# A change to a kernel

A Trainium2 kernel in raw Bass. Each change is traced through the code before it is run; then its result is given, and at the end why.

## The inputs

From the reference program:

~~~python
D_MODEL = 1024
BATCH = 1
SEQ = 512
DEPTH = 2
DEC_BATCH = 8
DEC_SEQ = 8
PAST_LEN = 4096
PAGE_SIZE = 128
N_AB = (DEPTH + 1) // 2
N_C = DEPTH // 2
D_A = D_MODEL // 2
POOL_WINDOWS = (2, 4, 8, 16)
N_POOL_GROUPS = len(POOL_WINDOWS)
POOL_GROUP = D_A // N_POOL_GROUPS
POOL_BUF = max(POOL_WINDOWS) - 1
D_B = D_MODEL // 2
CONV_K = 31
CONV_BUF = CONV_K - 1
D_C = D_MODEL
H_C = 8
CHUNK = 128
D_FF = 2816
FFN_K = 3
FFN_BUF = FFN_K - 1
EPS = 1e-6
kernel_name = "pool_conv_sgu_hybrid_step"
_drawn_inputs = setup_inputs
def setup_inputs(seed: int = 0) -> dict:
    key = jax.random.key(seed)
    ks = jax.random.split(key, 32)
    f32 = jnp.float32
    def nrm(k, shape, scale):
        return jax.random.normal(k, shape, f32) * scale
    return {
        "x_prompt": nrm(ks[0], (BATCH, SEQ, D_MODEL), 1.0),
        "x_sample": nrm(ks[1], (DEC_BATCH, DEC_SEQ, D_MODEL), 1.0),
        "state_pool": nrm(ks[2], (N_AB, DEC_BATCH, POOL_BUF, D_A), 1.0),
        "state_conv": nrm(ks[3], (N_AB, DEC_BATCH, CONV_BUF, D_B), 0.5),
        "state_ffn": nrm(ks[4], (DEPTH, DEC_BATCH, FFN_BUF, 2 * D_FF), 1.0),
        "mix_norm": 1.0 + nrm(ks[5], (DEPTH, D_MODEL), 0.02),
        "w_in_ab": nrm(ks[6], (N_AB, D_MODEL, D_A + 2 * D_B), D_MODEL ** -0.5),
        "pool_w": nrm(ks[7], (N_AB, N_POOL_GROUPS, POOL_GROUP, POOL_GROUP), POOL_GROUP ** -0.5),
        "pool_scale": 0.5 + nrm(ks[8], (N_AB, D_A), 0.05),
        "conv_w": nrm(ks[9], (N_AB, CONV_K, D_B), CONV_K ** -0.5),
        "conv_b": nrm(ks[10], (N_AB, D_B), 0.02),
        "conv_norm_g": 1.0 + nrm(ks[11], (N_AB, D_B), 0.02),
        "conv_norm_b": nrm(ks[12], (N_AB, D_B), 0.02),
        "w_out_ab": nrm(ks[13], (N_AB, D_A + D_B, D_MODEL), (D_A + D_B) ** -0.5),
        "w_in_c": nrm(ks[14], (N_C, D_MODEL, 2 * D_C), D_MODEL ** -0.5),
        "sgu_norm_g": 1.0 + nrm(ks[15], (N_C, D_C), 0.02),
        "sgu_norm_b": nrm(ks[16], (N_C, D_C), 0.02),
        "sgu_w": nrm(ks[17], (N_C, H_C, CHUNK, CHUNK), 0.5 * CHUNK ** -0.5),
        "sgu_bias": 1.0 + nrm(ks[18], (N_C, H_C, CHUNK), 0.1),
        "w_out_c": nrm(ks[19], (N_C, D_C, D_MODEL), D_C ** -0.5),
        "ffn_norm": 1.0 + nrm(ks[20], (DEPTH, D_MODEL), 0.02),
        "w_up": nrm(ks[21], (DEPTH, D_MODEL, 2 * D_FF), D_MODEL ** -0.5),
        "ffn_conv_w": nrm(ks[22], (DEPTH, FFN_K, 2 * D_FF), FFN_K ** -0.5),
        "ffn_conv_b": nrm(ks[23], (DEPTH, 2 * D_FF), 0.02),
        "w_down": nrm(ks[24], (DEPTH, D_FF, D_MODEL), D_FF ** -0.5),
        "final_norm": 1.0 + nrm(ks[25], (D_MODEL,), 0.02),
    }
def setup_inputs(seed=0):
    import zlib
    import numpy as np
    out = dict(_drawn_inputs(seed))
    spreads = {}
    factors = {'conv_b': 3.019,
     'conv_norm_g': 5.11,
     'conv_norm_b': 6.106,
     'sgu_norm_g': 23.207,
     'sgu_norm_b': 23.243,
     'ffn_conv_b': 3.2,
     'final_norm': 22.058,
     'pool_scale': 4.872,
     'ffn_norm': 2.768,
     'sgu_bias': 3.212}
    for name, (base, spread) in spreads.items():
        noise = np.random.default_rng([zlib.crc32(name.encode()), seed]).standard_normal(out[name].shape)
        drawn = base * np.exp(spread * noise) if base else spread * noise
        out[name] = __import__('jax').numpy.asarray(drawn.astype(out[name].dtype))
    for name, factor in factors.items():
        out[name] = (out[name] * factor).astype(out[name].dtype)
    return out
~~~

## The kernel

This version passes the check below. Parts that the changes do not touch are left out, as marked.

~~~python
from contextlib import ExitStack
import concourse.bass as bass
from concourse import mybir
F32 = mybir.dt.float32
F32R = mybir.dt.float32r
ALU = mybir.AluOpType
ACT = mybir.ActivationFunctionType
P = 128
PSUM_BANK = 512
WINDOWS = (2, 4, 8, 16)
def hybrid_trunk(nc, x_prompt, x_sample, state_pool, state_conv, state_ffn, mix_norm, w_in_ab, pool_w,
                 pool_scale, conv_w, conv_b, conv_norm_g, conv_norm_b, w_out_ab, w_in_c, sgu_norm_g,
# ... lines 13 to 18 left out
    T = PR + SM
    HALF = T // 2
    KD = D // P
    DH = D // 2
    KH = DH // P
    DF = w_down.shape[1]
    KF = DF // P
    GROUPS = ((0, 8), (8, 8), (16, KF - 16))
# ... lines 27 to 38 left out
    U_OUT0 = U_IN0 + N_IN0
    U_FFN0 = U_OUT0 + 2 * KD
    N_FFN = 2 * KF + len(GROUPS) * KD
# ... lines 42 to 46 left out
    U_GROUP = [sum(2 * n + KD for _, n in GROUPS[:g]) for g in range(len(GROUPS))]
    POOL_ORDER = tuple(reversed(range(KH)))
# ... lines 49 to 53 left out
    for g, u in zip(POOL_ORDER, POOL_UNIT):
        IN0[u] = g
    assert KH == 4 and not any(u % 4 for u in (U_OUT0, U_FFN0, U_IN1, U_OUT1, U_FFN1, *U_GROUP))
    def tiles_of(u):
        if U_OUT0 <= u < U_FFN0:
            return KH
        for f in U_FFN:
            for b, (_, n) in zip(U_GROUP, GROUPS):
# ... lines 62 to 66 left out
    X_FINAL = (None, U_OUT0 + KD, U_IN1 - KD, U_OUT1, N_UNITS - KD)
# ... lines 68 to 91 left out
    with ExitStack() as ctx:
        def sb(name, shape, dt=F32):
            return ctx.enter_context(nc.sbuf_tensor(name, shape, dt))
        def sem(name):
            return ctx.enter_context(nc.semaphore(name))
        ctx.enter_context(nc.allow_non_contiguous_dma(reason="small state rows"))
        X = sb("residual", [P, KD, T])
        xh = sb("x_hi", [P, KD, T], F32R)
        xl = sb("x_lo", [P, KD, T], F32R)
        hh = sb("h_hi", [P, KD, T], F32R)
        hl = sb("h_lo", [P, KD, T], F32R)
        w_raw = [sb(f"w_raw{s}", [P, KD * P]) for s in range(2)]
        w_hi = [sb(f"w_hi{s}", [P, KD * P], F32R) for s in range(4)]
        w_lo = [sb(f"w_lo{s}", [P, KD * P], F32R) for s in range(4)]
        par = sb("params", [P, NPAR])
        state_T = sb("ffn_state_T", [P, 2, NS * FB, 2 * KF])
        ident = sb("ident", [P, P])
        ones = sb("ones", [P, P])
        rstd = sb("rstd", [P, T])
        sq = sb("squares", [P, 2, T])
# ... lines 112 to 117 stand in the diff
        ARENA = 14800
        arena = sb("arena", [P, ARENA])
        diag = sq[:, :, :].rearrange("p a t -> p (a t)")[:, 0:RT * P].rearrange("p (r c) -> p r c", r=RT)
        def cut(start, *dims):
            n = 1
            for d in dims:
                n *= d
            assert start + n <= ARENA, (start, n)
            v = arena[:, start:start + n]
            if len(dims) == 2:
                v = v.rearrange("p (a b) -> p a b", a=dims[0])
            return v
        x_rows = cut(0, RT, D)
        conv_o = cut(0, KH, T)
        ag = cut(KH * T, 4, T)
        X1 = RT * D
        par_rows = cut(X1, 6, P)
        pool_rows = cut(X1 + 6 * P, DH)
# ... lines 136 to 138 left out
        d_t = [cut(D0, T), cut(D0 + T, T), sq[:, 0, :], sq[:, 1, :]]
# ... lines 140 to 145 left out
        new_x = sqacc[:, 0:KH * SM].rearrange("p (a b) -> p a b", a=KH)
        new_glu = sqacc[:, KH * SM:2 * KH * SM].rearrange("p (a b) -> p a b", a=KH)
# ... lines 148 to 177 left out
        const_ready, ident_ready, corr_ready = sem("const_ready"), sem("ident_ready"), sem("corr_ready")
# ... lines 179 to 181 left out
        sq_ready, sq_added = sem("sq_ready"), sem("sq_added")
        var_mm, std_ready, rinv_ready, diag_ready = sem("var_mm"), sem("std_ready"), sem("rinv_ready"), sem("diag_ready")
# ... lines 184 to 191 left out
        ya_read, ya_hi, ya_ready = sem("ya_read"), sem("ya_hi"), sem("ya_ready")
        mean_mm, cent_ready = sem("mean_mm"), sem("cent_ready")
# ... lines 194 to 208 left out
        xg_ready, y_T, yrow_ready, y_scaled, st_y = sem("xg_ready"), sem("y_T"), sem("yrow_ready"), sem("y_scaled"), sem("st_y")
# ... lines 210 to 216 left out
        def _(sp):
# ... lines 218 to 253 left out
            load_rows(U_OUT0, KD, w_out_ab[0, 0:DH])
            load_rows(U_OUT0 + KD, 4, w_out_ab[0, DH:D])
# ... lines 256 to 259 left out
            load_rows(U_OUT0 + KD + 4, 4, w_out_ab[0, DH:D], 4)
            for layer in range(2):
# ... lines 262 to 265 left out
                for (t0, n), ub in zip(GROUPS, U_GROUP):
# ... lines 267 to 284 left out
        def _(pe):
            def products(q, k, r_at, nk, rh, rl, first, final):
                for n, (w, r) in enumerate(((w_hi, rh), (w_hi, rl), (w_lo, rh))):
                    for half in range(2):
                        last = nc.tensor.matmul(PS[:, 2 * (q % 2) + half, 0:HALF], w[q][:, k * P:(k + 1) * P],
                                                r[:, r_at, half * HALF:(half + 1) * HALF],
                                                start=(first and n == 0), stop=(final and n == 2))
# ... lines 292 to 296 left out
            def unit(q, u, nk, rh, rl, ready=None, base=0, middle=None, r0=0, order=None):
                weights(u)
                order = order or range(nk)
                for at, k in enumerate(order):
                    if ready is not None:
                        pe.wait_ge(ready, base + at + 1)
                    last = products(q, k, r0 + k, nk, rh, rl, at == 0, at == nk - 1)
                    if middle is not None and at == nk // 2:
                        middle()
                last.then_inc(unit_done, 1)
# ... lines 307 to 316 left out
            def row_sums(src, first=True, final=True):
                for r in range(RT):
                    lo = r * P if r < CH else T - P
                    last = nc.tensor.matmul(PS[:, S0, r:r + 1], src[:, lo:lo + P], ones[:, 0:1],
                                            start=(first and r == 0), stop=(final and r == RT - 1),
                                            skip_group_check=True)
                return last
            def spread(r):
                pe.wait_ge(diag_ready, r + 1)
                nc.tensor.matmul(PS[:, M0, 0:PR], ones[:, :], diag[:, 0:CH, :], start=True, stop=True)
                nc.tensor.matmul(PS[:, M1, 0:SM], ones[:, :], diag[:, CH, P - SM:P], start=True, stop=True)\
                    .then_inc(bc_mm, 1)
            def norm_sums(n, r):
                pe.wait_ge(sq_added, (KD - 1) * (n + 1))
                row_sums(sqacc).then_inc(var_mm, 1)
# ... lines 332 to 337 left out
                for r in range(CH):
                    nc.tensor.transpose(PS[:, b, r * P:(r + 1) * P], x_rows[:, r, k * P:(k + 1) * P], ident[:, :])
                nc.tensor.transpose(PS[:, b + 1, 0:SM], x_rows[0:SM, CH, k * P:(k + 1) * P], ident[0:SM, 0:SM])\
                    .then_inc(xT, 1)
            def first_products(k):
                for q in range(2):
                    if k == 0:
                        weights(q)
                    pe.wait_ge(xl_ready, k + 1)
                    last = products(q, k, k, KD, xh, xl, k == 0, k == KD - 1)
                    if k == KD - 1:
                        last.then_inc(unit_done, 1)
            pe.wait_ge(ident_ready, 1)
            pe.wait_ge(ld_mix, 16)
            nc.tensor.transpose(PS[:, 0, 0:2 * KD], par_rows[0:2 * KD, 0, :], ident[0:2 * KD, 0:2 * KD]).then_inc(p0_T, 1)
            pe.wait_ge(ld_xs, 16)
            for k in range(KD):
# ... lines 355 to 367 stand in the diff
            for c in range(KH):
# ... lines 369 to 374 stand in the diff
                last = nc.tensor.transpose(PS[:, S0, at:at + n], par_rows[0:n, b, :], ident[0:n, 0:n])
                at += n
            last.then_inc(setup_T, 1)
            pe.wait_ge(ld_cs, 32)
            pe.wait_ge(rstd_ready, 1)
            pe.wait_ge(p0_ready, 2)
            for b in range(2):
                for c in range(KH):
                    last = nc.tensor.transpose(PS[:, M0 + b, c * 4 * CB:(c + 1) * 4 * CB],
                                               conv_rows[0:4 * CB, b, c * P:(c + 1) * P],
                                               ident[0:4 * CB, 0:4 * CB])
                last.then_inc(setup_T, 1)
            def conv_taps(c):
                pe.wait_ge(glu_ready, 2 * c + 2)
                if c:
                    pe.wait_ge(conv_whole, c)
                for n in range(PE_TAPS):
# ... lines 392 to 399 left out
            def pool_map(n):
# ... lines 401 to 406 left out
                for half in range(2):
                    last = nc.tensor.matmul(PS[:, M0 + half, 0:HALF], poolw[:, POOL_ORDER[n], :],
# ... lines 409 to 411 left out
                for half in range(2):
                    last = nc.tensor.matmul(PS[:, M0 + half, 0:HALF], ones[:, :],
                                            conv_o[:, c, half * HALF:(half + 1) * HALF],
                                            start=(c == 0), stop=(c == KH - 1))
                return last
            def in_units(*us):
                for u in us:
                    unit(u % 4, U_IN0 + u, KD, xh, xl)
            in_units(2, 3)
            conv_taps(0)
            in_units(4, 5, 6)
            conv_taps(1)
            in_units(7, 8, 9)
            pool_map(0)
            in_units(10)
            pool_map(1)
            in_units(11)
# ... lines 429 to 452 stand in the diff
            pe.wait_ge(new_packed, KH)
            for g in range(KH):
                last = nc.tensor.transpose(PS[0:SM, M1, g * P:(g + 1) * P], new_x[:, g, :], ident[:, :])
            last.then_inc(so_T, 1)
            ya_unit(7)
            def yb_unit(m):
                unit(m % 4, U_OUT0 + KD + m, KH, hh, hl, h_lo_ready if m == 0 else None, 0, r0=KH)
            yb_unit(0)
            pe.wait_ge(so_rows, 2)
            for c in range(KH):
                nc.tensor.transpose(PS[0:CB, M0, c * P:(c + 1) * P], glu[:, c, PR:PR + CB], ident[:, :])
            pe.wait_ge(new_packed, KH + 1)
            for c in range(KH):
                last = nc.tensor.transpose(PS[0:SM, M1, c * P:(c + 1) * P], new_glu[:, c, :], ident[:, :])
            last.then_inc(so_T, 1)
            for m in range(1, 6):
                yb_unit(m)
# ... lines 470 to 478 left out
            def plain_units(u0, nk, rh, rl, n):
                with pe.Fori(0, n // 4) as i:
                    for q in range(4):
                        unit(q, i * 4 + (u0 + q), nk, rh, rl)
            def ffn(layer):
                n = 2 * layer + 1
                r = (2, 5)[layer]
                for g, ((t0, nt), ub) in enumerate(zip(GROUPS, U_GROUP)):
                    u0 = U_FFN[layer] + ub
                    last_group = g == len(GROUPS) - 1
                    if g == 0:
                        unit(0, u0, KD, xh, xl, xl_ready, KD * n)
                        norm_sums(n, r)
                        def middle():
# ... lines 493 to 496 left out
                            spread(r)
                        unit(1, u0 + 1, KD, xh, xl, middle=middle)
                        unit(2, u0 + 2, KD, xh, xl)
                        unit(3, u0 + 3, KD, xh, xl)
                        plain_units(u0 + 4, KD, xh, xl, 2 * nt - 4)
                    else:
                        plain_units(u0, KD, xh, xl, 2 * nt)
                    ud = u0 + 2 * nt
                    two_units(ud, nt, hh, hl, h_lo_ready, H_FFN[layer] + t0)
# ... lines 506 to 515 left out
                    if not last_group or layer == 0:
                        unit(2, ud + 2, nt, hh, hl)
                        unit(3, ud + 3, nt, hh, hl)
                        for q in range(4):
                            unit(q, ud + 4 + q, nt, hh, hl)
            def out_rows(j, m):
                pe.wait_ge(xg_ready, m + 1)
                if isinstance(m, int) and m == 0:
                    pe.wait_ge(stash_rows_ready, 4)
                else:
                    pe.wait_ge(yrow_ready, m * 2)
                for r in range(CH):
                    nc.tensor.transpose(PS[:, M0, r * P:(r + 1) * P], xg[:, j, r * P:(r + 1) * P], ident[:, :])
                nc.tensor.transpose(PS[:, M1, 0:P], xg[:, j, T - P:T], ident[:, :]).then_inc(y_T, 1)
            ffn(0)
            unit(0, U_IN1, KD, xh, xl, xl_ready, KD * 2)
            norm_sums(2, 3)
            def middle1():
                pe.wait_ge(stash_rows_ready, 2)
                spread(3)
            unit(1, U_IN1 + 1, KD, xh, xl, middle=middle1)
# ... lines 537 to 542 left out
            unit(2, U_IN1 + 2, KD, xh, xl)
            unit(3, U_IN1 + 3, KD, xh, xl)
# ... lines 545 to 567 left out
            def v_mean():
                pe.wait_ge(vsum, KD - 1)
                for half in range(2):
                    last = nc.tensor.matmul(PS[:, S0 + half, 0:HALF], ones[:, :],
                                            sq[:, 0, half * HALF:(half + 1) * HALF], start=True, stop=True)
                last.then_inc(mean_mm, 1)
            def v_var():
                pe.wait_ge(vsq_added, KD - 1)
                pe.wait_ge(cent_ready, KH + KD)
                row_sums(sqacc).then_inc(var_mm, 1)
            def turn_and_gate(m):
                if m < KD:
                    v_turn(m)
                if m > 0:
                    gate(m - 1)
            uu = U_IN1 + KD
            unit(0, uu, KD, xh, xl, middle=v_mean)
            unit(1, uu + 1, KD, xh, xl)
            unit(2, uu + 2, KD, xh, xl, middle=v_var)
            spread(4)
            for m in range(3, KD):
                unit(m % 4, uu + m, KD, xh, xl, middle=lambda: turn_and_gate(2 * (m - 3)))
                if m < KD - 1:
                    turn_and_gate(2 * (m - 3) + 1)
            two_units(U_OUT1, KD, hh, hl, h_lo_ready, H_MIX[1])
            unit(2, U_OUT1 + 2, KD, hh, hl)
            unit(3, U_OUT1 + 3, KD, hh, hl)
            plain_units(U_OUT1 + 4, KD, hh, hl, KD - 4)
            ffn(1)
# ... lines 597 to 607 stand in the diff
            act.dma_start(x_rows[0:SM, CH, :], xs_rows).then_inc(ld_xs, 16)
            def split(slot, u, pair, nk):
                act.wait_ge(raw_ready[slot % 2], (pair + 1) * 16)
                if not isinstance(u, int) or u >= 4:
                    act.wait_ge(unit_done, u - 3)
                nc.scalar.activation(w_hi[slot][:, 0:nk * P], w_raw[slot % 2][:, 0:nk * P], ACT.Copy).then_inc(hi_ready, 1)
            def split_n(u):
                if u < N_UNITS:
                    split(u % 4, u, u // 2, tiles_of(u))
            def norm_in(n, m, r, gname, gi):
                gain_hi(n, m, gname, gi)
                square(n, m, r)
            def gain_hi(n, m, gname, gi):
                act.wait_ge(*((x_ready, m + 1) if n == 0 else (acc_free, X_FINAL[n] + m + 1)))
                nc.scalar.activation(xh[:, m, :], X[:, m, :], ACT.Identity, bias=0.0,
                                     scale=pcol(gname, gi)).then_inc(xh_ready, 1)
            def square(n, m, r):
                if m == 0:
                    if r:
                        act.wait_ge(var_mm, r)
                        act.wait_ge(bc_mm, r)
                elif m >= 3:
                    act.wait_ge(sq_added, (KD - 1) * n + m - 2)
                dst = sqacc[:, :] if m == 0 else sq[:, m % 2, :]
                nc.scalar.activation(dst, X[:, m, :], ACT.Square).then_inc(sq_ready, 1)
            def root(r, width):
                act.wait_ge(var_mm, r + 1)
                nc.scalar.activation(std[:, :], PS[:, S0, 0:RT], ACT.Sqrt, bias=eps[:, 0:1],
                                     scale=1.0 / width).then_inc(std_ready, 1)
            def take_rstd(r, dst):
# ... lines 638 to 643 stand in the diff
            for m in range(KD):
                act.wait_ge(xT, m + 1)
                nc.scalar.activation(X[:, m, PR:T], PS[:, S0 + 2 * (m % 2) + 1, 0:SM], ACT.Copy).then_inc(xs_ready, 1)
                act.wait_ge(xs_ready, m + 1)
                gain_hi(0, m, "mix_norm", m)
                if m < 2:
                    split_n(m)
                square(0, m, 0)
            split_n(2)
            root(0, D)
            take_rstd(0, rstd)
            nc.scalar.activation(par[:, 2 * KD:NP0], PS[:, M1, P + 2 * KD:P + NP0], ACT.Copy).then_inc(p0_ready, 1)
            split_n(3)
            act.wait_ge(setup_T, 2)
            nc.scalar.activation(par[:, NP0:NPAR], PS[:, S0, 0:NPAR - NP0], ACT.Copy).then_inc(setup_ready, 1)
            for c in range(KH):
                last = nc.scalar.activation(
# ... lines 661 to 695 left out
            def pool_hi(n):
                g = POOL_ORDER[n]
# ... lines 698 to 701 left out
                nc.scalar.activation(hh[:, g, :], d_t[n], ACT.Copy).then_inc(ya_hi, 1)
# ... lines 703 to 709 left out
                    products(0)
                if u == 4:
                    diagonals(1)
                if u == 5:
                    products(1)
                if u == 7:
                    sigmoid(2)
                if u == 8:
                    diagonals(2)
                if u == 9:
                    products(2)
                if u == 10:
                    pool_hi(0)
            pool_hi(1)
            sigmoid(3)
            split_n(U_OUT0 + 3)
            diagonals(3)
# ... lines 727 to 732 stand in the diff
                act.dma_start(dst, dst_rows[0:n, :]).then_inc(st_out, 16)
            def conv_square(c):
                act.wait_ge(cent_ready, c + 1)
                if c == 0:
                    act.wait_ge(ya_ready, KH)
                nc.scalar.activation(d_t[c], conv_o[:, c, :], ACT.Square).then_inc(csq_ready, 1)
            for m in range(1, KD):
                split_n(U_OUT0 + m + 3)
                if m == 4:
                    for c in range(KH):
# ... lines 743 to 748 stand in the diff
                        act.wait_ge(cn_ready, c + 1)
                        nc.scalar.activation(conv_o[:, c, :], conv_o[:, c, :], ACT.Silu, bias=pcol("conv_norm_b", c),
# ... lines 751 to 756 stand in the diff
                    state_rows_out(2, M1, SM, out_rows0[3], pool_sample[0, :, PB - DS:PB, :])
            for m in range(KD):
                split_n(U_OUT0 + KD + m + 3)
                if m == 0:
                    act.wait_ge(so_T, 2)
                    state_rows_out(3, M0, CB, out_rows0[0], conv_prompt[0, 0])
                    state_rows_out(4, M1, SM, out_rows0[1], conv_sample[0, :, CB - DS:CB, :])
                if m == 6:
                    act.wait_ge(fs_T, 1)
                    st = state_T[:, :, :, :].rearrange("p l a b -> p (l a b)")
                    for b, (bank, n) in enumerate(((M0, 4 * P), (M1, 4 * P), (S1, 3 * P))):
                        nc.scalar.activation(st[:, b * 4 * P:b * 4 * P + n], PS[:, bank, 0:n], ACT.Copy)\
                            .then_inc(fs_ready, 1)
                norm_in(1, m, 2, "ffn_norm", m)
            def ffn(layer):
                n = 2 * layer + 1
                r = (2, 5)[layer]
                for g, ((t0, nt), ub) in enumerate(zip(GROUPS, U_GROUP)):
                    u0 = U_FFN[layer] + ub
                    c0 = layer * KF + t0
                    def product_hi(i):
                        act.wait_ge(h_ready, i + (c0 + 1))
                        dst = hh[:, i, :] if isinstance(i, int) else \
                            hh[:, bass.ds(i, 1), :].rearrange("p a t -> p (a t)")
# ... lines 781 to 783 left out
                    def step(i, ahead, before=None, start=False):
                        for j in range(2):
# ... lines 786 to 791 left out
                            act.wait_ge(acc_free, i * 2 + (u0 + j + 1))
                            act.wait_ge(pad_ready, (i + c0) * 2 + (j + 1))
                            ti = i + (t0 + j * KF)
                            nc.scalar.activation(cv[:, j, :], up[:, j, 0:CL], ACT.Identity,
                                                 bias=pcol("ffn_conv_b", ti + layer * 2 * KF),
                                                 scale=pcol("ffn_conv_w", ti + layer * FK * 2 * KF)).then_inc(tap0_ready, 1)
                            if j == 0:
                                act.wait_ge(tap_ready, (i + c0) * 2 + 1)
                                nc.scalar.activation(cv[:, 0, :], cv[:, 0, :], ACT.Silu).then_inc(silu_ready, 1)
                    for e in range(2):
                        step(e, lambda j: split_n(u0 + 2 * e + j + 3), e - 1 if e else None, start=(g == 0 and e == 0))
                    more = nt // 2 - 1 if nt == KD else nt // 2 - 2
                    with act.Fori(0, more) as b:
                        for e in range(2):
                            step(b * 2 + (2 + e), lambda j: split((2 * e + j + 3) % 4, b * 4 + (u0 + 4 + 2 * e + j + 3),
                                                                  b * 2 + (u0 + 4 + 2 * e + j + 3) // 2, KD),
                                 b * 2 + (1 + e))
# ... lines 809 to 820 stand in the diff
                                act.wait_ge(st_ffn, 48)
                                act.wait_ge(h_lo_ready, H_FFN[0] + KF)
                                act.dma_start(gate_w_rows, sgu_w[0].rearrange("h i j -> i h j")).then_inc(ld_gw, 16)
                                act.dma_start(gate_b.rearrange("p h i -> p (h i)"),
                                              sgu_bias.rearrange("l h i -> l (h i)").to_broadcast([P, KD * P]))\
                                    .then_inc(ld_gb, 16)
                            norm_in(2, m, r + 1, "mix_norm", KD + m)
                        else:
# ... lines 829 to 839 stand in the diff
                np_, ns_ = FB * 2 * KF, NS * FB * 2 * KF
                last_n = ns_ % P
                nc.scalar.activation(sr[0:np_, 0:P], PS[0:np_, M0, 0:P], ACT.Copy)
                nc.scalar.activation(sr[:, P:4 * P], PS[:, M0, P:4 * P], ACT.Copy).then_inc(stash_rows_ready, 1)
                nc.scalar.activation(sr[:, 4 * P:6 * P], PS[:, M1, 0:2 * P], ACT.Copy)
                nc.scalar.activation(sr[0:last_n, 6 * P:7 * P], PS[0:last_n, M1, 2 * P:3 * P], ACT.Copy)\
                    .then_inc(stash_rows_ready, 1)
                act.wait_ge(stash_rows_ready, 2 * layer + 2)
                fp = ffn_prompt[layer].rearrange("b r (t p) -> (b r t) p", p=P)
                fs = ffn_sample[layer].rearrange("s r (t p) -> (s r t) p", p=P)
                act.dma_start(fp, stash_rows[0:np_, 0, :]).then_inc(st_ffn, 16)
                nf = ns_ // P
                act.dma_start(fs[0:nf * P, :].rearrange("(b q) p -> q b p", q=P),
                              stash_rows[:, 1:1 + nf, :]).then_inc(st_ffn, 16)
                act.dma_start(fs[nf * P:ns_, :], stash_rows[0:last_n, 1 + nf, :]).then_inc(st_ffn, 16)
            def take_y(m):
                act.wait_ge(y_T, m + 1)
                nc.scalar.activation(y_rows[:, 0:CH, m * P:(m + 1) * P],
                                     PS[:, M0, :].rearrange("p (r c) -> p r c", r=CH), ACT.Copy).then_inc(yrow_ready, 1)
                nc.scalar.activation(y_rows[P - SM:P, CH, m * P:(m + 1) * P], PS[P - SM:P, M1, 0:P], ACT.Copy)\
                    .then_inc(yrow_ready, 1)
            ffn(0)
            def v_square(m):
                act.wait_ge(cent_ready, KH + m + 1)
                if m == 0:
                    act.wait_ge(bc_mm, 4)
                    act.wait_ge(var_mm, 4)
                elif m >= 3:
                    act.wait_ge(vsq_added, m - 2)
                dst = sqacc[:, :] if m == 0 else sq[:, m % 2, :]
# ... lines 870 to 903 left out
            def uz_hi(m):
                act.wait_ge(uz_ready, m + 1)
                nc.scalar.activation(hh[:, m, :], U[:, m, :], ACT.Copy).then_inc(hh_ready, 1)
# ... lines 907 to 915 left out
            take_rstd(4, rstd_v)
            split_n(uu + 6)
            for m in range(3):
                v_affine(m)
            v_take(0)
            for m in range(3, KD):
                v_affine(m)
            for m in range(1, KD):
                if m % 2:
                    split_n(uu + 7 + m // 2)
                if m >= 2:
                    uz_hi(m - 2)
                v_take(m)
            uz_hi(KD - 2)
            uz_hi(KD - 1)
            for m in range(KD):
                split_n(U_OUT1 + m + 3)
# ... lines 933 to 939 stand in the diff
                act.wait_ge(y_scaled, (r + 1) // 2)
                act.dma_start(yp_rows[:, r, :], y_rows[:, r, :]).then_inc(st_y, 16)
        @block.gpsimd
        def _(pool):
            nc.gpsimd.memset(ones[:, :], 1.0).then_inc(const_ready, 1)
            pool.wait_ge(const_ready, 1)
            nc.gpsimd.affine_select(out=ident[:, :], in_=ones[:, :], compare_op=ALU.is_equal, fill=0.0, base=0,
                                    pattern=[[-1, P]], channel_multiplier=1).then_inc(ident_ready, 1)
            nc.gpsimd.memset(eps[:, :], EPS).then_inc(const_ready, 1)
            at = 0
            for w in WINDOWS:
                for j in range(w - 1):
                    nc.gpsimd.memset(corr[:, at:at + 1], w / (j + 1)).then_inc(corr_ready, 1)
                    at += 1
            def split(slot, u, nk):
                pool.wait_ge(hi_ready, u + 1)
                nc.gpsimd.tensor_tensor(w_lo[slot][:, 0:nk * P], w_raw[slot % 2][:, 0:nk * P],
# ... lines 957 to 960 left out
            def add_square(m):
                pool.wait_ge(sq_ready, m + 1)
                if m > 1:
                    pool.wait_ge(sq_added, m - 1)
                nc.gpsimd.tensor_tensor(sqacc[:, :], sqacc[:, :], sq[:, m % 2, :], ALU.add).then_inc(sq_added, 1)
# ... lines 966 to 973 left out
            def windows(n):
                g = POOL_ORDER[n]
# ... lines 976 to 1006 left out
            def pool_lo(n):
                g = POOL_ORDER[n]
                pool.wait_ge(ya_hi, n + 1)
                nc.gpsimd.tensor_tensor(hl[:, g, :], d_t[n], hh[:, g, :].bitcast(F32), ALU.subtract)\
                    .then_inc(ya_ready, 1)
# ... lines 1012 to 1036 left out
            split_n(U_OUT0 + 3)
# ... lines 1038 to 1044 left out
            for m in range(1, 2 * KD):
                split_n(U_OUT0 + m + 3)
# ... lines 1047 to 1049 left out
            def ffn(layer):
                for g, ((t0, nt), ub) in enumerate(zip(GROUPS, U_GROUP)):
# ... lines 1052 to 1075 left out
                    first = 0
                    if g == 0:
                        for e in range(2):
                            step(e, lambda j: split_n(u0 + 2 * e + j + 3), start=(e == 0))
                        first = 1
                    end = nt // 2 if nt == KD else nt // 2 - 1
                    with pool.Fori(first, end) as b:
                        for e in range(2):
                            step(b * 2 + e, lambda j: split((2 * e + j + 3) % 4, b * 4 + (u0 + 2 * e + j + 3), KD))
                    for i in range(2 * end, nt):
                        step(i, lambda j: split_n(u0 + 2 * i + j + 3))
                    ud = u0 + 2 * nt
                    for m in range(KD):
                        split_n(ud + m + 3)
            ffn(0)
            nc.gpsimd.memset(block_w, 0.0).then_inc(bw_zero, 1)
            for m in range(KD):
# ... lines 1093 to 1097 left out
                if m == 1:
                    pool.wait_ge(acc_free, U_IN1 + 2)
                    pool.wait_ge(bc_mm, 4)
                    nc.gpsimd.tensor_tensor(sq[:, 0, :], V[:, 0, :], V[:, 1, :], ALU.add).then_inc(vsum, 1)
                elif m > 1:
                    pool.wait_ge(acc_free, U_IN1 + m + 1)
                    pool.wait_ge(vsum, m - 1)
                    nc.gpsimd.tensor_tensor(sq[:, 0, :], sq[:, 0, :], V[:, m, :], ALU.add).then_inc(vsum, 1)
# ... lines 1106 to 1114 left out
        def _(dve):
# ... lines 1116 to 1120 left out
            def add_square(n, m):
                dve.wait_ge(sq_ready, KD * n + m + 1)
                if m > 1:
                    dve.wait_ge(sq_added, (KD - 1) * n + m - 1)
                nc.vector.tensor_tensor(sqacc[:, :], sqacc[:, :], sq[:, m % 2, :], ALU.add).then_inc(sq_added, 1)
            def residual(u, m):
                dve.wait_ge(unit_done, u + 1)
                nc.vector.tensor_tensor(halves(X[:, m, :]), acc(u % 2), halves(X[:, m, :]), ALU.add)\
                    .then_inc(acc_free, 1)
# ... lines 1130 to 1217 left out
            conv(1, 1)
            evacuate(6)
            conv(1, 2)
            evacuate(7)
            combine(1)
            make_glu(2)
            conv(2, 0)
            evacuate(8)
            conv(2, 1)
            evacuate(9)
            conv(2, 2)
            evacuate(10)
            evacuate(11)
            make_glu(3)
            conv(3, 0)
            combine(2)
            residual(U_OUT0, 0)
# ... lines 1235 to 1254 stand in the diff
            for c in range(KH):
                nc.vector.tensor_tensor(conv_o[:, c, :], conv_o[:, c, :], rstd[:, :], ALU.mult).then_inc(cn_ready, 1)
            residual(U_OUT0 + 6, 6)
            for c in range(KH):
                dve.wait_ge(hh_ready, c + 1)
                nc.vector.tensor_tensor(hl[:, KH + c, :], conv_o[:, c, :], hh[:, KH + c, :].bitcast(F32), ALU.subtract)\
                    .then_inc(h_lo_ready, 1)
            residual(U_OUT0 + 7, 7)
            for m in range(KD):
                dve.wait_ge(acc_free, U_OUT0 + m + 1)
                residual(U_OUT0 + KD + m, m)
                x_lo(1, m, "ffn_norm", m)
                if m:
                    add_square(1, m)
            def ffn(layer):
                n = 2 * layer + 1
                r = (2, 5)[layer]
                for g, ((t0, nt), ub) in enumerate(zip(GROUPS, U_GROUP)):
                    u0 = U_FFN[layer] + ub
                    c0 = layer * KF + t0
                    def product_lo(i):
                        dve.wait_ge(hh_ready, i + (H_FFN[layer] + t0 + 1))
                        if isinstance(i, int):
                            hi_, lo_ = hh[:, i, :], hl[:, i, :]
                        else:
                            hi_ = hh[:, bass.ds(i, 1), :].rearrange("p a t -> p (a t)")
                            lo_ = hl[:, bass.ds(i, 1), :].rearrange("p a t -> p (a t)")
# ... lines 1282 to 1297 left out
                                nc.vector.scalar_tensor_tensor(
                                    out=cv[:, j, :], in0=up[:, j, k:k + CL],
                                    scalar=pcol("ffn_conv_w", ti + (layer * FK + k) * 2 * KF), in1=cv[:, j, :],
                                    op0=ALU.mult, op1=ALU.add).then_inc(tap1_ready if k == 1 else tap_ready, 1)
                        dve.wait_ge(silu_ready, i + c0 + 1)
                        dve.wait_ge(tap_ready, (i + c0) * 2 + 2)
                        nc.vector.tensor_tensor(cv[:, 2, :], cv[:, 0, :], cv[:, 1, :], ALU.mult).then_inc(h_ready, 1)
                    if g == 0:
                        factors(r)
                        dve.wait_ge(rstd_ready, r + 1)
                    step(0)
                    with dve.Fori(0, nt - 1) as i:
                        step(i + 1, i)
                    product_lo(nt - 1)
                    ud = u0 + 2 * nt
                    for m in range(KD):
                        residual(ud + m, m)
# ... lines 1315 to 1321 stand in the diff
            factors(3)
            dve.wait_ge(rstd_ready, 4)
            for m in range(KD):
                scaled(U_IN1 + m, V[:, m, :])
            uu = U_IN1 + KD
            def u_take(m):
                if m == 0:
                    dve.wait_ge(gw_T, 1)
                scaled(uu + m, U[:, m, :])
            def v_norm(m):
                nc.vector.tensor_tensor(V[:, m, :], V[:, m, :], rstd_v[:, :], ALU.mult).then_inc(vn_ready, 1)
            def z_bias(m):
                dve.wait_ge(z_mm, m + 1)
                nc.vector.tensor_tensor(V[:, m, 0:PR].rearrange("p (c i) -> p c i", c=CH),
                                        PS[:, S0, :].rearrange("p (c i) -> p c i", c=CH),
                                        gate_b[:, m:m + 1, :].to_broadcast([P, CH, P]), ALU.add).then_inc(zb_ready, 1)
                nc.vector.tensor_tensor(smp(V[:, m, PR:T]), smp(PS[:, S1, 0:SM]),
# ... lines 1339 to 1343 left out
            def uz_lo(m):
                dve.wait_ge(uz_ready, m + 1)
                dve.wait_ge(hh_ready, H_MIX[1] + m + 1)
                nc.vector.tensor_tensor(hl[:, m, :], U[:, m, :], hh[:, m, :].bitcast(F32), ALU.subtract)\
                    .then_inc(h_lo_ready, 1)
            def v_center(m):
                nc.vector.scalar_tensor_tensor(out=halves(V[:, m, :]), in0=PS[:, S0:S1 + 1, 0:HALF],
                                               scalar=-1.0 / D, in1=halves(V[:, m, :]), op0=ALU.mult,
                                               op1=ALU.add).then_inc(cent_ready, 1)
            def add_v_square(m):
# ... lines 1354 to 1356 left out
                nc.vector.tensor_tensor(sqacc[:, :], sqacc[:, :], sq[:, m % 2, :], ALU.add).then_inc(vsq_added, 1)
# ... lines 1358 to 1385 left out
            for m in range(KD):
                residual(U_OUT1 + m, m)
# ... lines 1388 to 1392 left out
            dve.wait_ge(yrow_ready, 2 * KD)
# ... lines 1394 to 1428 left out
~~~

## The check

Each version is built for the chip and then run in the instruction-level simulator with its race detector on. The run must end, and the outputs must be finite and agree with the reference within bounds. A version can fail by a data race, a semaphore race, a deadlock, NaN or inf, wrong values, a read of memory that it has not written, or a refusal by the build. The simulator fills memory that was never written with NaN and refuses most reads of bytes that still belong to an earlier tile.

## Change 1, to the kernel above

~~~diff
--- before.py
+++ after.py
@@ -112,6 +112,7 @@
         sqacc = sb("squares_sum", [P, T])
         poolw = sb("pool_w_sb", [P, KH, P])
         eps = sb("eps", [P, 1])
+        table = sb("table", [P, 8])
         std = sb("std", [P, RT])
         rinv = sb("rinv", [P, RT])
         corr = sb("count_corr", [P, sum(WINDOWS) - len(WINDOWS)])
@@ -355,13 +356,14 @@
                 turn_x(k)
                 if k == 1:
                     pe.wait_ge(p0_ready, 1)
-                if k >= 2:
-                    first_products(k - 2)
-            first_products(KD - 2)
-            first_products(KD - 1)
+                if k >= 4:
+                    first_products(k - 4)
+            first_products(KD - 4)
+            first_products(KD - 3)
             pe.wait_ge(x_ready, KD)
             pe.wait_ge(xs_ready, KD)
             norm_sums(0, 0)
+            first_products(KD - 2)
             pe.wait_ge(ld_p0, 16 * (len(rows0) - 1))
             nc.tensor.transpose(PS[:, M1, P:P + NP0], par_rows[0:NP0, 0, :], ident[0:NP0, 0:NP0])
             pe.wait_ge(ld_par, 16 * 6)
@@ -369,6 +371,7 @@
                 last = nc.tensor.transpose(PS[:, S1, c * NS * PB:(c + 1) * NS * PB],
                                            pool_rows[0:NS * PB, c * P:(c + 1) * P], ident[0:NS * PB, 0:NS * PB])
             last.then_inc(setup_T, 1)
+            first_products(KD - 1)
             spread(0)
             at = 0
             for b, n in ((1, TAPS * KH), (2, FBLK), (3, FBLK), (4, FBLK), (5, FBLK)):
@@ -429,24 +432,21 @@
             conv_taps(2)
             pool_map(2)
             pool_map(3)
-            def ya_unit(m):
-                unit(m % 4, U_OUT0 + m, KH, hh, hl, ya_ready if m == 0 else None, 0, order=POOL_ORDER)
+            def ya_unit(m, middle=None):
+                unit(m % 4, U_OUT0 + m, KH, hh, hl, ya_ready if m == 0 else None, 0, middle, order=POOL_ORDER)
             ya_unit(0)
             for c in range(KH - 1):
                 pe.wait_ge(conv_whole, c + 1)
                 conv_mean(c)
             conv_taps(KH - 1)
-            for m in range(1, 4):
+            for m in range(1, 5):
                 ya_unit(m)
             pe.wait_ge(conv_whole, KH)
             conv_mean(KH - 1).then_inc(mean_mm, 1)
-            ya_unit(4)
+            ya_unit(5)
             pe.wait_ge(csq_added, KH - 1)
             row_sums(d_t[0]).then_inc(var_mm, 1)
-            ya_unit(5)
-            pe.wait_ge(cent_ready, KH)
-            spread(1)
-            ya_unit(6)
+            ya_unit(6, lambda: spread(1))
             pe.wait_ge(rstd_ready, 2)
             for g in range(KH):
                 nc.tensor.transpose(PS[0:PB, M0, g * P:(g + 1) * P], xa[:, g, PR:PR + PB], ident[:, :])
@@ -597,11 +597,13 @@
             ud = N_UNITS - KD
             nt = GROUPS[-1][1]
             for m in range(2, KD):
-                out_rows(m % 2, m - 2)
-                unit(m % 4, ud + m, nt, hh, hl)
+                unit(m % 4, ud + m, nt, hh, hl, middle=lambda: out_rows(m % 2, m - 2))
             out_rows(0, KD - 2)
+            pe.wait_ge(sq_added, (KD - 1) * 4 + KD - 2)
+            row_sums(sqacc, final=False)
+            pe.wait_ge(sq_ready, KD * 5)
+            row_sums(sq[:, 1, :], first=False).then_inc(var_mm, 1)
             out_rows(1, KD - 1)
-            norm_sums(4, 6)
         @block.scalar
         def _(act):
             act.dma_start(par_rows[0:2 * KD, 0, :], flat(mix_norm)).then_inc(ld_mix, 16)
@@ -638,6 +640,10 @@
                 act.wait_ge(bc_mm, r + 1)
                 nc.scalar.activation(dst[:, 0:PR], PS[:, M0, 0:PR], ACT.Copy)
                 nc.scalar.activation(dst[:, PR:T], PS[:, M1, 0:SM], ACT.Copy).then_inc(rstd_ready, 1)
+            def table_for(n, func):
+                nc.scalar.activation(table[:, n:n + 1], eps[:, 0:1], func)
+            act.wait_ge(const_ready, 2)
+            table_for(0, ACT.Sqrt)
             act.wait_ge(p0_T, 1)
             nc.scalar.activation(par[:, 0:2 * KD], PS[:, 0, 0:2 * KD], ACT.Copy).then_inc(p0_ready, 1)
             act.wait_ge(p0_ready, 1)
@@ -727,6 +733,7 @@
             pool_hi(2)
             pool_hi(3)
             products(3)
+            table_for(1, ACT.Sqrt)
             def state_rows_out(first, bank, n, dst_rows, dst):
                 nc.scalar.activation(dst_rows[0:n, :], PS[0:n, bank, :], ACT.Copy).then_inc(so_rows, 1)
                 act.wait_ge(so_rows, first)
@@ -743,6 +750,7 @@
                         conv_square(c)
                 if m == 5:
                     root(1, DH)
+                    table_for(2, ACT.Silu)
                 if m == 6:
                     take_rstd(1, rstd)
                     for c in range(KH):
@@ -751,6 +759,7 @@
                                              scale=pcol("conv_norm_g", c)).then_inc(cs_ready, 1)
                         act.wait_ge(cs_ready, c + 1)
                         nc.scalar.activation(hh[:, KH + c, :], conv_o[:, c, :], ACT.Copy).then_inc(hh_ready, 1)
+                    table_for(3, ACT.Sqrt)
                 if m == 7:
                     act.wait_ge(so_T, 1)
                     state_rows_out(1, M0, PB, out_rows0[2], pool_prompt[0, 0])
@@ -809,12 +818,14 @@
                     for i in range(2 * more + 2, nt):
                         step(i, lambda j: split_n(u0 + 2 * i + j + 3), i - 1)
                     product_hi(nt - 1)
+                    if g == len(GROUPS) - 1:
+                        table_for(4 + layer, ACT.Sqrt)
                     ud = u0 + 2 * nt
                     for m in range(KD):
                         split_n(ud + m + 3)
                         if g < len(GROUPS) - 1:
                             continue
-                        if m == 2:
+                        if m == 0:
                             stash_rows_out(layer)
                         if layer == 0:
                             if m == 4:
@@ -829,11 +840,11 @@
                             if m >= 2:
                                 take_y(m - 2)
                             act.wait_ge(acc_free, X_FINAL[4] + m + 1)
+                            square(4, m, r + 1)
                             nc.scalar.activation(xg[:, m % 2, :], X[:, m, :], ACT.Identity, bias=0.0,
                                                  scale=pcol("final_norm", m)).then_inc(xg_ready, 1)
-                            square(4, m, r + 1)
-                for m in range(KD - 2, KD) if layer else ():
-                    take_y(m)
+                if layer == 1:
+                    take_y(KD - 2)
             def stash_rows_out(layer):
                 act.wait_ge(stash_T, layer + 1)
                 sr = stash_rows.rearrange("p a b -> p (a b)")
@@ -933,7 +944,9 @@
                 norm_in(3, m, 5, "ffn_norm", KD + m)
             ffn(1)
             root(6, D)
+            take_y(KD - 1)
             act.wait_ge(rinv_ready, 7)
+            act.wait_ge(yrow_ready, 2 * KD)
             for r in (1, 3):
                 nc.scalar.activation(y_rows[:, r, :], y_rows[:, r, :], ACT.Copy, scale=rinv[:, r:r + 1])\
                     .then_inc(y_scaled, 1)
@@ -1235,20 +1248,20 @@
             conv(3, 1)
             residual(U_OUT0 + 1, 1)
             conv(3, 2)
+            residual(U_OUT0 + 2, 2)
             combine(3)
-            residual(U_OUT0 + 2, 2)
+            residual(U_OUT0 + 3, 3)
             dve.wait_ge(mean_mm, 1)
             for c in range(KH):
                 nc.vector.scalar_tensor_tensor(out=halves(conv_o[:, c, :]), in0=PS[:, M0:M1 + 1, 0:HALF],
                                                scalar=-1.0 / DH, in1=halves(conv_o[:, c, :]), op0=ALU.mult,
                                                op1=ALU.add).then_inc(cent_ready, 1)
-            residual(U_OUT0 + 3, 3)
+            residual(U_OUT0 + 4, 4)
             for c in (0, 2):
                 dve.wait_ge(csq_ready, c + 2)
                 nc.vector.tensor_tensor(d_t[c], d_t[c], d_t[c + 1], ALU.add).then_inc(csq_added, 1)
             dve.wait_ge(csq_added, 2)
             nc.vector.tensor_tensor(d_t[0], d_t[0], d_t[2], ALU.add).then_inc(csq_added, 1)
-            residual(U_OUT0 + 4, 4)
             factors(1)
             residual(U_OUT0 + 5, 5)
             dve.wait_ge(rstd_ready, 2)
@@ -1315,7 +1328,7 @@
                         if g == len(GROUPS) - 1:
                             if layer == 0:
                                 x_lo(2, m, "mix_norm", KD + m)
-                            if m:
+                            if 0 < m < KD - layer:
                                 add_square(2 * layer + 2, m)
             ffn(0)
             dve.wait_ge(st_ffn, 48)
~~~

### Trace

1. The diff, hunk by hunk.
- a. New SBUF `table` [P, 8], 32 bytes per partition.
- b. PE setup: `first_products` lags `turn_x` by 4; trip 6 follows `norm_sums(0, 0)`, trip 7 follows the S1 transposes. Banks 0 to 3, S0, M1, S1; `xl_ready`, `unit_done`.
- c. PE: `ya_unit` takes `middle`; `conv_mean(3)` after unit 4, `row_sums(d_t[0])` after unit 5, `spread(1)` inside unit 6; `pe.wait_ge(cent_ready, KH)` removed.
- d. PE tail: `out_rows` becomes a middle; `norm_sums(4, 6)` replaced by two `row_sums` on S0; `sq_added`, `sq_ready`, `var_mm`.
- e. ACT: `table_for` with columns 0, 1, 2, 3, 4+layer; new wait on `const_ready`.
- f. ACT: `stash_rows_out` at m=0; `square(4, ...)` before the `xg` write; `take_y(7)` after `root(6, D)`; wait on `yrow_ready`.
- g. DVE: residuals 2, 3, 4 move earlier; `add_square(4, 7)` dropped.

2. `table`. Columns 0 to 5 of 8 are each written once and never read, so there is no write pair and no unwritten read. `eps` comes from the second GpSimd increment of `const_ready`; the first is awaited by `pool.wait_ge(const_ready, 1)` before the second is issued, so value 2 means `eps` has landed. Sqrt and Silu of 1e-6 are finite; input and output are fp32 SBUF operands on ScalarE.

3. Setup on PE. `turn_x(k)` writes S0 to S0+3 (ACT reads `PS[:, S0 + 2 * (m % 2) + 1, ...]`); the products write banks 0 to 3. Does `norm_sums(0, 0)` now need anything behind it? It waits `sq_added >= 7`, which needs `square(0, 7, 0)`, which needs `xT` 8, `x_ready` 8, `sq_added` 5 and, of the splits, 0 and 1 only. None needs `unit_done`. ACT then runs `split_n(2)` (u < 4, no `unit_done` wait), `root(0)`, `take_rstd(0)` on `bc_mm` 1. PE reaches `spread(0)` after `first_products(7)`, which needs `xl_ready` 8, produced before `diag_ready` on the squares path. The interleaved `start=True` writes hit S0, S1, M0 and M1, not banks 0 to 3, so the open groups keep their bits. The M1 read of `par` still follows `take_rstd(0)`, and the transpose still precedes `spread(0)`.

4. The ya section, PE order: unit 0, means 0 to 2, taps 3, units 1 to 4, `conv_whole` 4, mean 3, unit 5, `csq_added` 3, `row_sums`, unit 6 with `spread(1)`. The accumulator wait sits in `weights` (left out); with two accumulators unit m needs residual m-2. Unit 4 needs residual 2, now before `combine(3)`, needing only unit 2. Unit 5 needs residual 3, before the `mean_mm` wait. Unit 6 needs residual 4, after centering. Every one is reachable. ACT: `split_n(U_OUT0 + 7)` at m=4 waits `unit_done >= U_OUT0 + 4`, that is unit 3; squares follow centering; m=5 waits unit 4, then `root(1)`. Unit 6 needs split U_OUT0+6, done at m=3. At m=6 the split waits unit 5, then `take_rstd(1)` waits `bc_mm` 2 from the middle of unit 6. No cycle forms.

5. Does the removed `cent_ready` wait leave `spread(1)` racing the centering reads of M0 and M1? `spread(1)` waits `diag_ready >= 2`, from `factors(1)`, which follows `root(1)`, `var_mm` 2, `csq_added` 3, `csq_ready` 4 and `conv_square(3)`, whose first line is `act.wait_ge(cent_ready, c + 1)` = 4. The chain carries the order. `diag` overlays `sq`, which holds `d_t[2]`, last read by the add that gives `csq_added` 3, also upstream. With nk=4 the middle fires at `at == 2`, once.

6. PE tail counts. `add_square` runs for m=1..7 in norms 0 to 3 (28) and now m=1..6 in norm 4, since `0 < m < KD - 1`; total 34. The wait is 7·4 + 6 = 34, matching. `sq_ready` reaches 8·5 = 40 at `square(4, 7, 6)`, which writes `sq[:, 1, :]` after `sq_added >= 28 + 5 = 33`, the add that read slot 1 for m=5. So `sqacc` holds tiles 0 to 6 and slot 1 holds tile 7.

7. PSUM accumulation. The Trainium skill, in PSUM — Partial Sum Buffer, states that a first matmul clears the written bits of the whole bank on the 32-partition quadrants it writes, and that later matmuls without the flag overwrite where the bit is clear and add where it is set. First call: r=0 clears S0, r=1..4 overwrite and set. Second call: no `start`, all five columns add. No other matmul touches S0 between the calls; `out_rows` uses M0 and M1. `skip_group_check=True` covers both calls. `var_mm` goes to 7 on the last matmul, and `root(6)` waits 7. Matmuls complete in program order per that page.

8. Tail deadlock? PE unit m (2..7) runs `out_rows(m - 2)` mid-unit, needing `xg_ready` m-1 and `yrow_ready` 2(m-2), i.e. `take_y(m-3)`, issued at ACT trip m-1 before its `acc_free` wait. ACT trip m: `take_y(m-2)` needs the middle of unit m, then `acc_free` needs residual m. Trip 2: `take_y(0)` needs unit 2's middle, needing `xg` 0 and `stash_rows_ready` 4, now given at m=0. Trip 7: `take_y(5)` from unit 7. Then `out_rows(0, 6)` needs `xg_ready` 7 and `yrow_ready` 12; `take_y(6)` gives 14; `row_sums` needs 34 and 40, both independent of it; `out_rows(1, 7)` needs 14; ACT runs `root(6)`, then `take_y(7)`, giving 16. The lambda is called within its own trip, so `m` is current. All of it drains.

9. `xg` slot m%2 is rewritten at trip m after `take_y(m-2)` waited `y_T >= m-1`, so the transposes of that slot are complete. For m >= 3 `square(4, m)` waits `sq_added >= 28 + m - 2`, fed by earlier squares.

10. `stash_rows_out` at m=0 waits `stash_T`. The PE lines 506 to 515 that raise it are left out; they follow `two_units(ud, ...)`. Those two units need splits ud and ud+1, done earlier, and no residual later than ACT's position. `split_n(ud + 3)` waits `unit_done >= ud`, already met. ACT's `norm_in` or `xg` for m=0 comes after, and DVE's residual 0 needs only unit ud. Its reads of M0 and M1 now end earlier, and `out_rows` m=0 still waits `stash_rows_ready` 4.

11. Final scaling. `root(6)` reads S0 while PE writes M0 and M1, different banks. ACT's in-place scaling of rows 1 and 3 reads what `take_y(7)` wrote; `act.wait_ge(yrow_ready, 2 * KD)` orders it. DVE keeps `dve.wait_ge(yrow_ready, 2 * KD)`; the `rinv_ready` 7 producer is in left-out lines, and either placement is reachable since `take_y(7)` precedes ACT's `rinv_ready` wait.

12. No printed line shows a fault. The riskiest places are `spread(1)` without its `cent_ready` wait, closed by `act.wait_ge(cent_ready, c + 1)` through the `diag_ready` chain, and the split sum on S0, closed by the counts 34 and 40. Residual risk lies in the left-out `stash_T` and `turn_x` lines. The forecast is a pass.

Verdict before the run: it passes the check (chance of passing: 80 in 100).

### Result

The version passed the check.

## Why change 1 passed

A near version failed with a data race:

~~~text
RaceCondition: Single-core race (core 0)
READ(arena) without proper synchronization with prior op WRITE(arena) which is Activation instruction #726, but this READ is only synchronized with Activation instructions through #725.
Prior Instruction I-9298 : ACT Activation wait:S[y_T]>=8 out=[dt.float32@arena_set+6700:[[14800, 128], [1024, 4], [1, 128]]] in=[dt.float32@psum_set+3072:[[4096, 128], [1, 512]], 0, 1, 0] func=ActivationFunctionType.Copy  update:S[yrow_ready]++1
[cut]
~~~

From that version to this one:

~~~diff
--- before.py
+++ after.py
@@ -947,4 +947,5 @@
             take_y(KD - 1)
             act.wait_ge(rinv_ready, 7)
+            act.wait_ge(yrow_ready, 2 * KD)
             for r in (1, 3):
                 nc.scalar.activation(y_rows[:, r, :], y_rows[:, r, :], ACT.Copy, scale=rinv[:, r:r + 1])\
~~~

The tightest place is the tail on ScalarE. The change moves `take_y(KD - 1)` behind `root(6, D)`, so, without the added wait on `yrow_ready`, only a wait on `rinv_ready` stands between it and the in-place scaling of `y_rows[:, r, :]` for r in (1, 3). That wait says nothing about when the copy out of `PS[:, M0, :]` lands. The rule comes from the message: a read needs a wait that covers the prior write, also on the same engine, where an explicit drain serves too. The Trainium skill, in VectorE: DVE Perf Modes, reports same-engine reads by the next op, with no semaphore between the two, as stale on trn2 for VectorE and for a ScalarE accumulator output; this exact ScalarE pair on a chip is not run.

The near version lacks `act.wait_ge(yrow_ready, 2 * KD)`. Its prior instruction I-9298 waits `y_T >= 8`, writes a [128, 4, 128] pattern of `arena` and increments `yrow_ready`: the first copy of `take_y(7)`. The read is cut from the message; it is likely the scaling of row 1. It was covered only through #725, while the write is #726.

Eight calls of `take_y` give two increments each, so 16 = `2 * KD` is the final count and covers both copies of `take_y(7)`. The producer of `rinv_ready` 7 is left out, but the race shows that it does not wait for `take_y(7)`. It likely follows `root(6, D)`, which in the near version is the ScalarE instruction just before the write, fitting #725; in the earlier kernel `root(6, D)` came after `take_y(7)`.

The trace in hindsight. Step 11 decided it: it paired the scaling with `take_y(7)` and named `act.wait_ge(yrow_ready, 2 * KD)`. Step 12 left this access out of its riskiest places, though the near version fails there. 34, 40, 33, 12, 14 and 16 recount. Steps 3, 4, 5 and 10 rested on left-out lines: the banks of `turn_x`, the producer of `xl_ready`, the waits in `weights`, the body of `factors`, and the increment of `stash_T`. The pass settles these for the simulator, along with the removed `cent_ready` wait and the two-part sum on S0.

To carry over. When a reordering moves a write to just before a read of the same bytes on the same engine, check that a wait at a count that covers the write, or an explicit drain, stands between them; a wait on another engine's semaphore covers it only if that engine, before its increment, had passed a wait that covers the write, be it on a later compute instruction of the writing engine or through other engines.
